# A change to a kernel

A Trainium2 kernel in raw Bass. Each change is traced through the code before it is run; then its result is given, and at the end why.

## The inputs

From the reference program:

~~~python
D_MODEL = 1024
BATCH = 1
SEQ = 256
DEPTH = 1
CHUNK = 64
D_MIX = D_MODEL
N_GROUPS = 4
GROUP_W = D_MIX // N_GROUPS
HEAD_DIM = 64
FOX_HEADS = GROUP_W // HEAD_DIM
FOX_DH = HEAD_DIM
Q_BLOCK = 128
FOX_BIAS_INIT = 2.0
GDN_HEADS = GROUP_W // HEAD_DIM
GDN_DK = HEAD_DIM
GDN_DV = HEAD_DIM
GDN_CONV = 4
HG_HEADS = GROUP_W // HEAD_DIM
HG_DK = HEAD_DIM
HG_DV = HEAD_DIM
HG_KW = HG_HEADS * HG_DK
GLA_HEADS = GROUP_W // HEAD_DIM
GLA_DV = HEAD_DIM
GLA_DK = HEAD_DIM // 2
GLA_KW = GLA_HEADS * GLA_DK
GLA_RANK = 16
GLA_NORM = 16.0
LA_BLOCK = 16
D_FF = ((8 * D_MODEL // 3 + 255) // 256) * 256
FFN_CONV = 3
EPS = 1e-6
IN_SIZES = (
    3 * GROUP_W, FOX_HEADS,
    3 * GROUP_W, GDN_HEADS, GDN_HEADS, GROUP_W,
    HG_KW, HG_KW, GROUP_W, GROUP_W,
    2 * GLA_KW, GROUP_W, GLA_RANK, GROUP_W,
)
IN_COLS = sum(IN_SIZES)
DEPTH_2 = 2
N_A_LAYERS = DEPTH_2 // 2
N_B_LAYERS = DEPTH_2 - N_A_LAYERS
CONV_WIDTH = 3
N_HEADS = 8
HEAD_DIM_2 = D_MODEL // (2 * N_HEADS)
def setup_inputs(seed=0):
    out = dict(first_inputs(seed))
    for name, value in second_inputs(seed + 1).items():
        if name != "x":
            out[name + "_2"] = value
    return out
def setup_inputs(seed=0):
    import zlib
    import numpy as np
    out = dict(_drawn_inputs(seed))
    spreads = {}
    factors = {'fox_b_f': 67.952, 'gla_b_gk': 3.324, 'ffn_conv_b': 2.87, 'g_pre_ple_2': 4.64}
    for name, (base, spread) in spreads.items():
        noise = np.random.default_rng([zlib.crc32(name.encode()), seed]).standard_normal(out[name].shape)
        drawn = base * np.exp(spread * noise) if base else spread * noise
        out[name] = jnp.asarray(drawn.astype(out[name].dtype))
    for name, factor in factors.items():
        out[name] = (out[name] * factor).astype(out[name].dtype)
    return out
~~~

## The kernel

This version passes the check below. Parts that the changes do not touch are left out, as marked.

~~~python
import math
from contextlib import ExitStack
import numpy as np
import concourse.bass as bass
from concourse import mybir
F = mybir.dt.float32
R = mybir.dt.float32r
I32 = mybir.dt.int32
ALU = mybir.AluOpType
ACT = mybir.ActivationFunctionType
AX = mybir.AxisListType.X
P = 128
TOK = 256
# ... lines 14 to 17 left out
RING = 3
# ... lines 19 to 24 left out
HEADS = 4
DH = 64
CHUNK = 64
GROUP = 256
# ... lines 29 to 38 left out
MIX_ORDER = ("small", "gdn_q", "gdn_k", "gdn_v", "hg_q", "fox_q", "fox_k", "fox_v", "hg_f", "gla_qk",
             "hg_i", "gla_v", "gdn_z", "hg_g", "gla_g")
BLOCK_OF = {n: i for i, n in enumerate(MIX_ORDER)}
CHANNEL_MAJOR = ("gdn_q", "gdn_k", "gdn_v", "hg_q", "gla_qk")
TOKM = {n: i for i, n in enumerate(("fox_q", "fox_k", "fox_v", "hg_f", "hg_i", "gla_v", "gdn_z", "hg_g", "gla_g"))}
# ... lines 44 to 47 left out
MASK = {n: i for i, n in enumerate(MASKS)}
# ... lines 49 to 56 left out
ROW, N_ROW = {}, 0
for _name, _n in (("fox_b_f", 4), ("gdn_dt", 4), ("gdn_a_log", 4), ("fox_on", 64),
                  ("gdn_on", 64), ("hg_on", 64), ("gla_on", 64), ("b_gk", 128), ("lambda", 256)):
    ROW[_name] = N_ROW
# ... lines 61 to 82 left out
def build(nc, weights, small_in, x_in, masks_in, ident_in, channel_in, row_in, w_gk_in, p_in, table_in,
          onehot_in, flip_in, out):
    bias_dram = nc.dram_tensor("bias_by_distance", (N_HEADS, N_DIST), F, kind="Internal").ap()
    with ExitStack() as ctx:
        sems = {}
        def sem(name):
            if name not in sems:
                sems[name] = ctx.enter_context(nc.semaphore(name))
            return sems[name]
# ... lines 92 to 101 left out
        row = sb("row", [P, N_ROW])
# ... lines 103 to 106 left out
        nlf_hi = sb("nlf_hi", [P, TT, HEADS], R)
        nlf_lo = sb("nlf_lo", [P, TT, HEADS], R)
        gd_hi = sb("gd_hi", [P, TT, HEADS], R)
        gd_lo = sb("gd_lo", [P, TT, HEADS], R)
        zeros_r = sb("zeros_r", [P, 512], R)
# ... lines 112 to 130 left out
        tokm = place([P, TT, len(TOKM), GROUP])
# ... lines 132 to 134 left out
        chm = place([P, 12, TOK])
# ... lines 136 to 181 left out
        a_top = place([P, 8, P])
        assert arena["at"] <= dec_at
        arena["at"] = dec_at
        a_la = place([P, 16, P])
        la_hi = rounded("la_hi", [P, TT, len(TOKM) * GROUP], tokm_at)[:, :, 0:3 * P]
        PS = ctx.enter_context(nc.psum_tensor("PS", [P, 8, 512], F))
# ... lines 188 to 227 left out
        r_1 = xn[:, 0, 768:1024]
# ... lines 229 to 236 left out
        def ch(name, j=0):
            return channel[:, PC[name] + j:PC[name] + j + 1]
        def rows(name, n):
            return row[:, ROW[name]:ROW[name] + n]
        def unit(v, n):
            return v.rearrange("p (u o) -> p u o", o=1).to_broadcast([P, v.shape[1], n])
        def units(v, n):
            return v.rearrange("p (o m) -> p o m", o=1).to_broadcast([P, n, v.shape[1]])
        def group_view(grp):
            return xn[:, :, grp * GROUP:(grp + 1) * GROUP]
        def u_of(t, h):
            return (h % 2) * 4 + t * 2 + h // 2
        def la_unit(t, h):
            return 8 * (h // 4) + u_of(t, h % 4)
# ... lines 251 to 254 left out
            at = (t * 2 + (h % 4) // 2) * CHUNK
            return PS[c * CHUNK:(c + 1) * CHUNK, 2 * (h // 4) + h % 2, at:at + CHUNK]
        def la_top_unit(h):
# ... lines 258 to 263 stand in the diff
        ALL_UNITS = [(t, h) for t in range(TT) for h in range(HEADS)]
        def th(v):
            return v.rearrange("p t h -> p (t h)")
        raw_loaded = [sem(f"raw_loaded{s}") for s in range(RING)]
# ... lines 268 to 278 left out
        def _(sp):
# ... lines 280 to 289 left out
            def weights_in(n):
                sp.wait_ge(lo_ready, n - RING + 1)
                sp.dma_start(raw[:, n % RING, :], weights[n - 1]).then_inc(raw_loaded[n % RING], 16)
            sp.dma_start(w_gk, w_gk_in).then_inc(sem("ident_and_channel"), 16)
            weights_in(3)
            sp.dma_start(row[:, :], row_in.partition_broadcast(P)).then_inc(sem("mix_inputs"), 16)
# ... lines 296 to 299 left out
            with sp.Fori(2, 1 + whole) as i:
                for s in range(RING):
                    sp.wait_ge(lo_ready, RING * i + (s - RING + 1))
# ... lines 303 to 312 left out
        def _(pool):
# ... lines 314 to 320 left out
            pool.memset(zeros_r[:, :].bitcast(F), 0.0).then_inc(once("zeros")[0], 1)
# ... lines 322 to 335 left out
        def _(pe):
            def mm(o, lhs, rhs, start=True, stop=True):
                return pe.matmul(o, lhs, rhs, start=start, stop=stop)
# ... lines 339 to 367 left out
            def add(o, lhs, rhs, start=False, stop=False):
                return pe.matmul(o, lhs, rhs, start=start, stop=stop, skip_group_check=True)
            def columns_by_chunk(p, n0, banks, operand):
                a_hi, a_lo = operand
                for k in range(KC):
                    for lo in range(2):
                        pe.wait_ge(lo_chunk if lo else hi_chunk, chunk_at(p, k))
                        for j, bank in enumerate(banks):
                            slot = (n0 + j) % RING
# ... lines 377 to 477 left out
                pe.wait_ge(sem("proj_bank_read0"), 1)
# ... lines 479 to 484 left out
                    last = mm(PS[:, 2, t * P:(t + 1) * P], gk_t[:, t * P:(t + 1) * P], w_gk)
                last.then_inc(sem("gk_projected"), 1)
# ... lines 487 to 496 stand in the diff
                    if MIX_ORDER[n] in CHANNEL_MAJOR:
                        at = k * 256 + f * P
                        ws_hi, ws_lo = w_hi[:, slot, at:at + P], w_lo[:, slot, at:at + P]
                        o = PS[:, bank, f * TOK:(f + 1) * TOK]
                        mm(o, ws_hi, h_hi[:, k, :], k == 0, False)
                        mm(o, ws_hi, h_lo[:, k, :], False, False)
                        last = mm(o, ws_lo, h_hi[:, k, :], False, k == KC - 1)
                    else:
                        at = slice(k * 256, (k + 1) * 256)
                        o = PS[:, bank, f * 256:(f + 1) * 256]
                        mm(o, h_hi[:, k, tok], w_hi[:, slot, at], k == 0, False)
                        mm(o, h_hi[:, k, tok], w_lo[:, slot, at], False, False)
                        last = mm(o, h_lo[:, k, tok], w_hi[:, slot, at], False, k == KC - 1)
                if f == 1:
                    last.then_inc(block_used, 1)
# ... lines 512 to 520 left out
            def gdn_channels():
                pe.wait_ge(*once("gdn_normed"))
                for s, v in enumerate((qn, kn, qi)):
                    w = v.rearrange("p (t c) d -> p t (c d)", t=TT)
                    for pair in range(2):
                        for t in range(TT):
                            last = pe.transpose(PS[:, s, pair * TOK + t * P:pair * TOK + (t + 1) * P],
                                                w[:, t, pair * P:(pair + 1) * P], ident[:, :])
                last.then_inc(sem("gdn_channel_major"), 1)
            def unit_of(v, t, h):
                return v[64 * (h % 2):64 * (h % 2) + 64, h // 2, t * P:(t + 1) * P]
            qn_t, kn_t, qi_t = chm[:, 0:2, :], chm[:, 2:4, :], chm[:, 4:6, :]
            bank2 = lambda b: PS[:, b:b + 2, :].rearrange("p b n -> p (b n)").rearrange("p (u n) -> p u n", n=P)
            def gdn_grams():
                pe.wait_ge(*once("gdn_copied"))
                for hh in range(2):
                    o = PS[:, 2 + hh, :]
                    add(o.rearrange("p (u n) -> p u n", n=P), exact("eye"), units(exact("gdn_add"), 4), start=True)
                    for part in (gd_hi, gd_lo):
# ... lines 540 to 547 stand in the diff
                    last = mm(bank2(6)[:, u_of(t, h), :], unit_of(kn_t, t, h), unit_of(qn_t, t, h))
                last.then_inc(once("qk_gram")[0], 1)
            def gdn_turn_decay():
                pe.wait_ge(*once("decay"))
                for u in range(8):
                    last = pe.transpose(bank2(2)[:, u, :], dec[:, u, :], ident[:, :])
                last.then_inc(once("decay_turned")[0], 1)
            def gdn_turn_m():
                pe.wait_ge(sem("m_ready"), 1)
                for u in range(8):
                    last = pe.transpose(bank2(0)[:, u, :], m_gd[:, u, :], ident[:, :])
                last.then_inc(once("m_turned")[0], 1)
            def gdn_cx(lv, g):
                pe.wait_ge(sem("inv_ready"), 2 * lv + g + 1)
                pe.wait_ge(sem("ct_ready"), 2 * lv + g + 1)
                for u in range(4 * g, 4 * g + 4):
                    last = mm(bank2(2)[:, u, :], c_t[:, u, :], inv[:, u, :])
                last.then_inc(sem("cx"), 1)
            def gdn_xcx(lv, g):
                pe.wait_ge(sem("cx_copied"), 2 * lv + g + 1)
                pe.wait_ge(sem("inv_t_ready"), 2 * lv + g + 1)
                for u in range(4 * g, 4 * g + 4):
                    if lv < 4:
                        mm(bank2(6)[:, u, :], inv_t[:, u, :], y_gd[:, u, :])
                    last = mm(bank2(0)[:, u, :], y_gd[:, u, :], inv_t[:, u, :])
                last.then_inc(sem("xcx"), 1)
            def gdn_solve():
                pe.wait_ge(sem("inv_t_ready"), 12)
# ... lines 576 to 581 stand in the diff
                last.then_inc(sem("solved"), 1)
            def gdn_state_in(c):
                t, half = divmod(c, 2)
# ... lines 585 to 589 left out
                for h in range(HEADS):
                    a = slice(64 * (h % 2), 64 * (h % 2) + 64)
                    bank, at = 3 * (h % 2), (h // 2) * DH
                    mm(PS[r, bank, at:at + DH], w_t[a, h // 2, tok], state[a, h // 2, :])
                    at += P * (1 + t)
                    last = mm(PS[r, bank, at:at + DH], qi_t[a, h // 2, tok], state[a, h // 2, :])
                last.then_inc(sem("w_state"), 1)
            def gdn_state_out(c):
# ... lines 598 to 600 left out
                for h in range(HEADS):
# ... lines 602 to 605 left out
                    last = mm(PS[r, 1, u * DH:(u + 1) * DH], a_qk[r, u_of(t, h), 64 * half:64 * half + 64], v_new[r, u, :])
                last.then_inc(sem("chunk_done"), 1)
            def fox_turn():
                pe.wait_ge(*once("fox_normed"))
                for s in range(2):
                    for pair in range(2):
                        for t in range(TT):
                            last = pe.transpose(PS[:, 6 + s, pair * TOK + t * P:pair * TOK + (t + 1) * P],
                                                tokm[:, t, s, pair * P:(pair + 1) * P], ident[:, :])
                last.then_inc(sem("fox_turned"), 1)
            def fox_logits(r):
                if r == 0:
                    pe.wait_ge(*once("fox_copied"))
                else:
                    pe.wait_ge(sem("fox_out_read"), r)
# ... lines 621 to 634 stand in the diff
            def fox_turn_probs(r):
                pe.wait_ge(sem("fox_probs"), 4 * (r + 1))
                for hh in range(2):
                    h = 2 * r + hh
                    pe.transpose(PS[:, 6 + hh, 2 * P:3 * P], probs0[:, h, :], ident[:, :])
                    for j in range(2):
                        last = pe.transpose(PS[:, 6 + hh, j * P:(j + 1) * P], probs1[:, h, j * P:(j + 1) * P], ident[:, :])
                last.then_inc(sem("fox_probs_turned"), 1)
            def fox_values(r):
                pe.wait_ge(sem("fox_probs_copied"), r + 1)
                for hh in range(2):
                    h = 2 * r + hh
                    v = lambda t: tokm[:, t, TOKM["fox_v"], h * DH:(h + 1) * DH]
                    o = PS[:, 6 + hh, 3 * P:512]
# ... lines 649 to 659 left out
            def la_exponents(k, part):
# ... lines 661 to 667 left out
                for t in range(TT):
                    first, second = MASK["e1"] + 2 * k, MASK["tri"] if k == 3 and t == 1 else MASK["e1"] + 2 * k + 1
# ... lines 670 to 675 left out
                last.then_inc(sem("hg_exps" if part == 0 else "gla_exps"), 1)
# ... lines 677 to 707 left out
            def la_all():
# ... lines 709 to 712 left out
                la_exponents(0, 1)
                project(BLOCK_OF["gdn_z"], 1)
                for lv in range(8):
# ... lines 716 to 725 stand in the diff
                pe.wait_ge(sem("proj_bank_read0"), BLOCK_OF["hg_i"] // 2 + 1)
                pe.wait_ge(sem("proj_bank_read1"), BLOCK_OF["gla_v"] // 2 + 1)
# ... lines 728 to 746 stand in the diff
            project(2, 0)
            turn_small()
            gk_product()
            project(2, 1)
            project(3, 0)
            gates()
            project(3, 1)
            project(4, 0)
            project(4, 1)
            gdn_tokens((0, 1), 1)
            project(5, 0)
            gdn_tokens((2,), 2)
            project(5, 1)
            project(6, 0)
            project(6, 1)
# ... lines 762 to 769 stand in the diff
                gdn_cx(lv, 0)
                gdn_cx(lv, 1)
                gdn_xcx(lv, 0)
                gdn_xcx(lv, 1)
            project(8, 1)
            gdn_solve()
            fox_turn()
            project(9, 0)
# ... lines 778 to 780 left out
            project(9, 1)
# ... lines 782 to 784 left out
            project(10, 0)
# ... lines 786 to 802 left out
                    pe.wait_ge(sem("group_normed"), 2)
# ... lines 804 to 807 left out
            def ffn(f, p):
                n0 = STEP[f"ffn{f}"]
                slot = lambda n: (n0 + n) % RING
# ... lines 811 to 814 left out
                def triple(n, at, pairs_done, odd, first=False):
                    bank = 6 if odd else 4
# ... lines 817 to 889 left out
            def turn_weights(h):
# ... lines 891 to 897 left out
                bank = h % 2 if h < 6 else h
# ... lines 899 to 956 left out
        def _(act):
            own, count = sem("act_own"), [0]
            def mark(ins):
                count[0] += 1
                ins.then_inc(own, 1)
# ... lines 962 to 964 left out
            def split(n, slot, lap, steady=True):
                act.wait_ge(raw_loaded[slot], 16 * lap)
                if steady:
                    act.wait_ge(block_used, n - (RING - 1))
                act.activation(w_hi[:, slot, :], raw[:, slot, :], ACT.Copy).then_inc(hi_ready, 1)
# ... lines 970 to 972 left out
            def prepare(p):
                hi = act_hi if PREP[p] == "kv" else h_hi
                for b in range(4):
                    if p == 0:
                        act.wait_ge(sem(f"x_loaded{b}"), 16)
                    for c in (2 * b, 2 * b + 1):
                        if p:
                            act.wait_ge(x_chunk, KC * (p - 1) + c + 1)
                        act.activation(hi[:, c, :], x[:, c, :], ACT.Identity, scale=ch(PREP[p], c)).then_inc(hi_chunk, 1)
# ... lines 982 to 1011 left out
            def mixed_hi(banks):
                for b in banks:
                    act.wait_ge(sem("mixed_turned"), b + 1)
                    act.activation(flat(act_hi[:, 2 * b:2 * b + 2, :]), PS[:, 4 + b, :], ACT.Copy).then_inc(sem("mixed_hi"), 1)
# ... lines 1016 to 1025 left out
            rstd_x(0, 6, (r_1, r_1_col))
            def block_hi(n):
                split(n, n % RING, n // RING + 1)
            def tokens_from(n):
                act.wait_ge(block_used, n + 1)
                for t in range(TT):
                    ins = act.activation(tokm[:, t, TOKM[MIX_ORDER[n]], :], PS[:, 4 + n % 2, t * GROUP:(t + 1) * GROUP],
                                         ACT.Copy, scale=r_1_col[:, 2 * t:2 * t + 1])
                ins.then_inc(sem(f"proj_bank_read{n % 2}"), 1)
            def gdn_last_tap(s, n):
                if s == 0:
# ... lines 1037 to 1043 stand in the diff
                act.wait_ge(sem("mix_inputs"), 32)
                act.wait_ge(sem("small_turned"), 1)
                act.activation(small.rearrange("p t n -> p (t n)"), PS[:, 1, 0:TT * SMALL], ACT.Copy) \
# ... lines 1047 to 1055 left out
            def gate_exps():
# ... lines 1057 to 1059 left out
                for hh in range(2):
# ... lines 1061 to 1072 left out
            def gdn_silu_qk():
                act.wait_ge(sem("gdn_taps"), 2)
                v = flat(chm[:, 0:4, :])
                act.activation(v, v, ACT.Silu).then_inc(sem("gdn_convolved"), 1)
            def silu_v_and_queries():
                act.wait_ge(sem("gdn_taps"), 3)
                v = flat(chm[:, 4:6, :])
                act.activation(v, v, ACT.Silu).then_inc(sem("gdn_convolved"), 1)
                act.wait_ge(sem("proj_bank_read0"), BLOCK_OF["hg_q"] // 2 + 1)
                v = flat(chm[:, 6:8, :])
                act.activation(v, v, ACT.Silu).then_inc(sem("queries_silu"), 1)
# ... lines 1084 to 1097 left out
            bank2 = lambda b: PS[:, b:b + 2, :].rearrange("p b n -> p (b n)")
            def gdn_grams():
                act.wait_ge(*once("decay_logs"))
                act.activation(flat(dec), bank2(2), ACT.Exp).then_inc(once("decay")[0], 1)
            def gdn_turn_decay():
                act.wait_ge(*once("decay_turned"))
                act.activation(flat(dec_t), bank2(2), ACT.Copy).then_inc(once("decay_t")[0], 1)
            def gdn_turn_m():
                act.wait_ge(*once("m_turned"))
                act.activation(flat(mt_gd), bank2(0), ACT.Copy).then_inc(once("mt_ready")[0], 1)
# ... lines 1108 to 1122 left out
                        .then_inc(sem("group_squares"), 1)
            def heads_rstd(k):
                act.wait_ge(sem("group_sums"), k + 1)
# ... lines 1126 to 1135 stand in the diff
                projected(act, "fox_k")
                act.activation(sq.rearrange("p (t s n) -> p t s n", t=TT, s=2), tokm[:, :, 0:2, :], ACT.Square) \
                    .then_inc(once("fox_squares")[0], 1)
            def fox_turn():
                act.wait_ge(sem("fox_turned"), 1)
                act.activation(flat(fq_t), PS[:, 6, :], ACT.Copy, scale=ch("fox_qn"))
                act.activation(flat(fk_t), PS[:, 7, :], ACT.Copy, scale=ch("fox_kn")).then_inc(once("fox_copied")[0], 1)
# ... lines 1143 to 1145 left out
            def fox_exps(r):
                act.wait_ge(sem("fox_max"), 2 * (r + 1))
                for hh in range(2):
                    h = 2 * r + hh
                    act.activation(probs0[:, h, :], PS[:, 6 + hh, 2 * P:3 * P], ACT.Exp, bias=stat[:, 24 + h:25 + h],
                                   accum_out=stat[:, 32 + h:33 + h]).then_inc(sem("fox_probs"), 1)
                    act.activation(probs1[:, h, :], PS[:, 6 + hh, 0:TOK], ACT.Exp, bias=stat[:, 28 + h:29 + h],
# ... lines 1153 to 1161 left out
            def la_turn_keys():
                act.wait_ge(sem("hg_keys_turned"), 1)
                act.activation(flat(chm[:, 9:11, :]), PS[:, 2, :], ACT.Copy).then_inc(sem("la_keys"), 1)
            def la_exps(k, part):
                tfn = lambda v: v.rearrange("p (f t n) -> p t f n", t=TT, n=P)
                slot = 2 * (k % 2)
                if part == 0:
# ... lines 1169 to 1171 left out
                    for j in range(2):
                        src = PS[:, 6:8, :].rearrange("p t (f l n) -> p t f l n", l=2, n=P)[:, :, :, j, :]
                        ins = act.activation(tfn(w_lv[:, slot + j, 0:512]), src, ACT.Exp)
                    ins.then_inc(sem("hg_exp"), 1)
                else:
                    act.wait_ge(sem("gla_exps"), k + 1)
                    src = PS[:, 6, :].rearrange("p (t l n) -> p l t n", l=2, n=P)
                    act.activation(w_lv[:, slot:slot + 2, 512:768].rearrange("p l (t n) -> p l t n", n=P), src, ACT.Exp) \
                        .then_inc(sem("level_exp"), 1)
            def la_diagonals():
                act.wait_ge(sem("hg_pairs_read"), 7)
                act.wait_ge(sem("gla_pairs_read"), 7)
                act.activation(a_la[0:CHUNK, :, 0:CHUNK], a_packed[0:CHUNK, :, :], ACT.Copy)
                act.activation(a_la[CHUNK:P, :, CHUNK:P], a_packed[CHUNK:P, :, :], ACT.Copy) \
                    .then_inc(sem("diagonals_spread"), 1)
# ... lines 1187 to 1200 left out
            tokens_from(BLOCK_OF["fox_q"])
            block_hi(7)
            tokens_from(BLOCK_OF["fox_k"])
            gdn_channels()
# ... lines 1205 to 1212 stand in the diff
            block_hi(10)
            for lv in range(5):
                gdn_cx(lv, 0)
                gdn_cx(lv, 1)
            gdn_solve()
            tokens_from(BLOCK_OF["hg_f"])
            fox_turn()
            projected(act, "hg_f")
            log_sigmoid(tokm[:, :, TOKM["hg_f"], :], 2)
# ... lines 1222 to 1227 left out
            tokens_from(BLOCK_OF["hg_i"])
# ... lines 1229 to 1232 left out
            tokens_from(BLOCK_OF["gla_v"])
# ... lines 1234 to 1238 left out
            tokens_from(BLOCK_OF["gdn_z"])
# ... lines 1240 to 1242 left out
            heads_rstd(0)
            tokens_from(BLOCK_OF["hg_g"])
            la_exps(2, 1)
# ... lines 1246 to 1256 stand in the diff
            mixed_hi((2, 3))
            block_hi(19)
            block_hi(20)
            prepare(1)
            def ffn(f, p):
                n0 = STEP[f"ffn{f}"]
                conv = PC[f"ffn_conv{f}"]
                def split_of(n_base, step, i):
                    split(n_base + step * i, n_base % RING, n_base // RING + 1 + step // RING * i)
                def last_tap(dst, src, q, half, ready):
                    for c in range(2):
# ... lines 1268 to 1270 left out
                        ins = act.activation(dst[:, c, :], src[:, c, :], ACT.Identity, scale=w, bias=b)
# ... lines 1272 to 1275 left out
                def up(q):
                    act.wait_ge(sem("gate_convolved"), q + (PAIRS * f + 1))
                    act.activation(s_gate, y_gate, ACT.Silu).then_inc(sem("gate_silu"), 1)
# ... lines 1279 to 1341 left out
            def ffn_and_ple(layer, p, q):
# ... lines 1343 to 1357 left out
                for part in range(5):
                    act.wait_ge(sem("ple_z"), 5 * layer + part + 1)
# ... lines 1360 to 1366 left out
            def product_squares(layer, q, part):
                act.wait_ge(sem("ple_product"), 5 * layer + part + 1)
# ... lines 1369 to 1375 left out
            for c in range(KC):
                act.activation(h_hi[:, c, :], x[:, c, :], ACT.Identity, scale=ch("pre_mix1", c)).then_inc(hi_chunk, 1)
# ... lines 1378 to 1385 left out
            def copy_weights(h):
# ... lines 1387 to 1389 left out
                bank = h % 2 if h < 6 else h
                act.activation(flat(at_wt[:, h % 4, :, :]), PS[:, bank, 0:384], ACT.Copy).then_inc(sem("att_copied"), 1)
# ... lines 1392 to 1469 left out
        def _(dve):
            own, count = sem("dve_own"), [0]
            def mark(ins):
                count[0] += 1
                ins.then_inc(own, 1)
# ... lines 1475 to 1482 left out
            tt, ts, stt = dve.tensor_tensor, dve.tensor_scalar, dve.scalar_tensor_tensor
            def split(n, slot):
                dve.wait_ge(hi_ready, n + 1)
                tt(w_lo[:, slot, :], raw[:, slot, :], w_hi[:, slot, :].bitcast(F), ALU.subtract).then_inc(lo_ready, 1)
# ... lines 1487 to 1489 left out
            pair = lambda b: PS[:, b, :].rearrange("p (c n) -> p c n", c=2)
# ... lines 1491 to 1495 left out
            def sum_of_x(p, dst):
# ... lines 1497 to 1501 left out
                tt(dst, dst, sq4[:, 3, :], ALU.add).then_inc(sem("x_sum"), 1)
            def mixed_lo(banks):
                for b in banks:
                    dve.wait_ge(sem("mixed_hi"), b + 1)
                    tt(act_lo[:, 2 * b:2 * b + 2, :], pair(4 + b), act_hi[:, 2 * b:2 * b + 2, :].bitcast(F), ALU.subtract) \
                        .then_inc(sem("mixed_split"), 1)
# ... lines 1508 to 1524 left out
            tt(small_t, PS[0:SMALL, 7, 0:TOK], r_1[0:SMALL, :], ALU.mult).then_inc(sem("proj_bank_read0"), 1)
# ... lines 1526 to 1544 left out
            def gate_parts():
# ... lines 1546 to 1549 left out
                mark(tt(nlf_lo[:, :, :], nlf, nlf_hi[:, :, :].bitcast(F), ALU.subtract))
                mark(tt(gd_lo[:, :, :], gd, gd_hi[:, :, :].bitcast(F), ALU.subtract))
                settle()
            def gk_logits():
                dve.wait_ge(sem("gk_projected"), 1)
                b = rows("b_gk", P).rearrange("p (o n) -> p o n", o=1).to_broadcast([P, TT, P])
                tt(la[:, :, 2, :], PS[:, 2, 0:256].rearrange("p (t n) -> p t n", t=TT), b, ALU.add) \
                    .then_inc(sem("gk_logits"), 1)
            def gk_logs():
# ... lines 1559 to 1561 left out
                link(stt(la[:, :, 2, :], la[:, :, 2, :], 0.0, s, ALU.min, ALU.subtract))
                mark(ts(la[:, :, 2, :], la[:, :, 2, :], 1.0 / 16.0, None, ALU.mult))
            def gate_products():
                dve.wait_ge(*once("gate_exps"))
                mark(tt(be_g, beta, e_g, ALU.mult))
# ... lines 1567 to 1573 stand in the diff
                dve.wait_ge(sem("gdn_last_tap"), s + 1)
# ... lines 1575 to 1581 stand in the diff
                dve.sem_inc(sem("gdn_taps"), 1)
# ... lines 1583 to 1589 stand in the diff
                stt(chm[:, 8, :], PS[:, 4 + n % 2, 0:TOK], 32.0 ** -0.5, r_1, ALU.mult, ALU.mult)
                tt(chm[:, 11, :], PS[:, 4 + n % 2, TOK:512], r_1, ALU.mult).then_inc(sem(f"proj_bank_read{n % 2}"), 1)
            def gdn_sums():
# ... lines 1593 to 1609 left out
            bank2 = lambda b: PS[:, b:b + 2, :].rearrange("p b n -> p (b n)").rearrange("p (u n) -> p u n", n=P)
            def gdn_grams():
                dve.wait_ge(*once("decay"))
                for t, h in ALL_UNITS:
                    u = u_of(t, h)
                    ins = stt(m_gd[:, u, :], bank2(0)[:, u, :], beta[:, t, h:h + 1], dec[:, u, :], ALU.mult, ALU.mult)
                ins.then_inc(sem("m_ready"), 1)
            def gdn_a_qk():
                dve.wait_ge(*once("decay_t"))
                dve.wait_ge(*once("qk_gram"))
                tt(a_qk, bank2(6), dec_t, ALU.mult).then_inc(sem("qk_gram_read"), 1)
            def gdn_first_inverse():
                dve.wait_ge(sem("m_ready"), 1)
                dve.wait_ge(*once("decay_turned"))
                for g in range(2):
                    mark(tt(half_units(inv, g), half_units(m_gd, g), units(mask("m1"), 4), ALU.mult))
                settle()
                for g in range(2):
# ... lines 1628 to 1637 stand in the diff
            def gdn_next_block(lv):
                for g in range(2):
                    dve.wait_ge(sem("cx"), 2 * lv + g + 1)
                    tt(half_units(c_t, g), half_units(mt_gd, g), units(mask(f"t{4 << lv}"), 4), ALU.mult) \
                        .then_inc(sem("ct_ready"), 1)
            def gdn_xcx(lv):
                for g in range(2):
                    dve.wait_ge(sem("xcx"), 2 * lv + g + 1)
                    if lv < 4:
                        tt(half_units(inv, g), half_units(inv, g), half_units(bank2(6), g), ALU.subtract) \
                            .then_inc(sem("inv_ready"), 1)
                    tt(half_units(inv_t, g), half_units(inv_t, g), half_units(bank2(0), g), ALU.subtract) \
# ... lines 1650 to 1675 left out
            def fox_and_gdn_norm():
# ... lines 1677 to 1681 left out
                mark(tt(v, v, rows("fox_on", DH).rearrange("p (a b d) -> p a b d", a=1, b=1).to_broadcast([P, TT, HEADS, DH]),
                        ALU.mult))
                settle()
            def gdn_gate():
                mark(tt(group_view(1), group_view(1), tokm[:, :, 6, :], ALU.mult))
                signal(sem("group_normed"), 1)
            def la_norm():
                dve.wait_ge(sem("group_rstd"), 2)
                for b in range(2):
                    src = PS[:, 6 + b, :].rearrange("p (t h d) -> p t h d", t=TT, d=DH)
                    s = stat[:, 8 + 8 * b:16 + 8 * b].rearrange("p (t h o) -> p t h o", t=TT, o=1).to_broadcast([P, TT, HEADS, DH])
                    mark(tt(by_head(group_view(2 + b)), src, s, ALU.mult))
                settle()
                v = xn[:, :, 2 * GROUP:4 * GROUP]
                mark(tt(v, v, tokm[:, :, 7:9, :].rearrange("p t g n -> p t (g n)"), ALU.mult))
                signal(sem("group_normed"), 1)
            def scale_queries():
# ... lines 1699 to 1710 stand in the diff
                mark(dve.tensor_copy(group_view(1), PS[:, 1, :].rearrange("p (t n) -> p t n", t=TT)))
                settle()
                for t in range(TT):
                    for hh in range(2):
                        v = group_view(1)[:, t, :].rearrange("p (h d) -> p h d", d=DH)[:, hh:hh + 3:2, :]
                        at = P * (1 + t)
                        ins = tt(v, v, PS[:, 3 * hh, at:at + P].rearrange("p (h d) -> p h d", d=DH), ALU.add)
# ... lines 1718 to 1762 left out
            def la_all():
# ... lines 1764 to 1782 left out
                def select(lv):
                    for hg in (True, False):
# ... lines 1785 to 1795 left out
                        else:
                            ins = dve.tensor_copy(a_top[:, 4:8, :].rearrange("p (b u) n -> p b (u n)", b=2),
# ... lines 1798 to 1803 left out
                for lv in range(8):
# ... lines 1805 to 1807 left out
                    if lv in (0, 2, 4):
                        block_lo(14 + lv // 2)
                    if lv == 1:
# ... lines 1811 to 1818 stand in the diff
            gdn_scale(0, 1)
            block_lo(3)
# ... lines 1821 to 1827 left out
            block_lo(4)
# ... lines 1829 to 1831 left out
            block_lo(5)
            gdn_taps(2, 3)
            hg_queries()
            gdn_sums()
# ... lines 1836 to 1847 stand in the diff
                gdn_xcx(lv)
                if lv == 1:
                    fox_scale()
                if lv == 3:
                    block_lo(9)
# ... lines 1853 to 1856 left out
            block_lo(10)
# ... lines 1858 to 1861 left out
            block_lo(11)
# ... lines 1863 to 1870 left out
            block_lo(12)
            fox_out(1)
            dve.sem_inc(sem("group_out"), 1)
# ... lines 1874 to 1881 stand in the diff
            mixed_lo((2, 3))
            block_lo(19)
# ... lines 1884 to 1909 left out
            def add_post(u, q, y, banks_first=False, between=None):
                scaled, done = sem("y_scaled"), [T_PARTS * q]
                dve.wait_ge(sem("y_rstd"), q + 1)
                def scale(b, half=None):
                    if half is None:
                        tt(y_scaled[b], y(b), units(r_y, 2), ALU.mult).then_inc(scaled, 1)
# ... lines 1916 to 1972 left out
            def ffn(f, p):
# ... lines 1974 to 1977 left out
                def read(z, bank, done, q, n_used):
                    dve.wait_ge(block_used, n_used)
                    tt(z, pair(bank), units(r_x[:, 0:TOK], 2), ALU.mult).then_inc(done, 1)
# ... lines 1981 to 1995 left out
                def triple(q, n_base, step, i, odd):
                    bank = 6 if odd else 4
                    split_of(n_base + 2, step, i)
                    read(z_gate, bank, sem("gate_read"), q, n_base + 1 + step * i)
                    gate(q)
                    split_of(n_base + 3, step, i)
                    read(z_up, bank + 1, sem("up_read"), q, n_base + 2 + step * i)
# ... lines 2003 to 2039 left out
            for i in range(4):
# ... lines 2041 to 2046 left out
                tt(s_gate, pair(sc_banks[i][0]), units(r_x2, 2), ALU.mult).then_inc(sem("sc_gc"), 1)
                dve.wait_ge(sem("sc_gc"), i + 1)
                dve.wait_ge(block_used, n + 2)
                tt(y_up, s_gate, pair(sc_banks[i][1]), ALU.mult).then_inc(sem("sc_product"), 1)
# ... lines 2051 to 2068 left out
            def ffn_and_ple(layer, p, q):
# ... lines 2070 to 2078 left out
                row = p + 1
# ... lines 2080 to 2087 left out
                def product(b, half=None):
                    dve.wait_ge(sem("gate_sigmoid"), 5 * layer + (b + 1 if half is None else b + half + 1))
# ... lines 2090 to 2123 left out
            def keys(j):
                idx = ATT_ORDER.index(("k", j))
                dve.wait_ge(block_used, a0 + idx + 1)
                tt(k_t[:, 2 * j:2 * j + 2, :], pair(ATT_BANK[idx]), units(r_x[:, 0:TOK], 2), ALU.mult).then_inc(sem("kq_read"), 1)
# ... lines 2128 to 2247 left out
        for part in (1, 2, 0):
# ... lines 2249 to 2278 left out
    for lv in range(6):
# ... lines 2280 to 2282 left out
    for lv in range(6):
# ... lines 2284 to 2287 left out
    for lv in range(7):
# ... lines 2289 to 2293 left out
    add = {"fox_add": c <= r, "gdn_add": same & (c <= r)}
    rows = [np.where(add[n], 0.0, NEG) if n in add else one[n] + np.zeros((P, P)) for n in MASKS]
    return np.stack(rows, axis=1).astype(np.float32)
def distance_one_hot():
    dist = 255 - np.arange(N_DIST)
    n, exact, far = 32, 16, 128
# ... lines 2300 to 2303 left out
def kernel(**inputs):
# ... lines 2305 to 2307 left out
    row = np.concatenate([a["fox_b_f"][0], a["gdn_dt_bias"][0], a["gdn_a_log"][0],
# ... lines 2309 to 2324 left out
~~~

## The check

Each version is built for the chip and then run in the instruction-level simulator with its race detector on. The run must end, and the outputs must be finite and agree with the reference within bounds. A version can fail by a data race, a semaphore race, a deadlock, NaN or inf, wrong values, a read of memory that it has not written, or a refusal by the build. The simulator fills memory that was never written with NaN and refuses most reads of bytes that still belong to an earlier tile.

## Change 1, to the kernel above

~~~diff
--- before.py
+++ after.py
@@ -258,6 +258,8 @@
             return 4 * (h // 4) + (h % 2) * 2 + (h % 4) // 2
         def half_units(v, g):
             return v[:, 4 * g:4 * g + 4, :]
+        def bank_of_block(n):
+            return {3: 7, 4: 6}.get(n, 4 + n % 2)
         def projected(engine, what):
             n = BLOCK_OF[what]
             engine.wait_ge(sem(f"proj_bank_read{n % 2}"), n // 2 + 1)
@@ -487,10 +489,10 @@
             def exact(name):
                 return level_masks[:, MASK[name], :]
             def project(n, f):
-                slot, bank = n % RING, 4 + n % 2
+                slot, bank = n % RING, bank_of_block(n)
                 if f == 0:
                     block_ready(n)
-                    if n > 2:
+                    if n > 4:
                         pe.wait_ge(sem(f"proj_bank_read{n % 2}"), n // 2)
                 tok = slice(f * P, (f + 1) * P)
                 for k in range(KC):
@@ -540,8 +542,9 @@
                         g = part[:, :, hh:hh + 3:2].rearrange("p t (h o) -> p t h o", o=1).to_broadcast([P, TT, 2, P])
                         add(o.rearrange("p (t h n) -> p t h n", t=TT, n=P), exact("blk_tri"), g)
                 for t, h in ALL_UNITS:
+                    mm(bank2(0)[:, u_of(t, h), :], unit_of(kn_t, t, h), unit_of(kn_t, t, h))
+                for t, h in ALL_UNITS:
                     u = u_of(t, h)
-                    mm(bank2(0)[:, u, :], unit_of(kn_t, t, h), unit_of(kn_t, t, h))
                     last = add(bank2(2)[:, u, :], ngd[:, t, h:h + 1].to_broadcast([P, P]), mask("blk_tri"))
                 last.then_inc(once("decay_logs")[0], 1)
                 for t, h in ALL_UNITS:
@@ -576,6 +579,8 @@
                 for t, h in ALL_UNITS:
                     m, u = u_of(t, h), t * HEADS + h
                     mm(PS[:, 2, u * DH:(u + 1) * DH], inv_t[:, m, :], vb[:, u, :])
+                for t, h in ALL_UNITS:
+                    m, u = u_of(t, h), t * HEADS + h
                     a = 64 * (h % 2)
                     at = (h // 2) * TOK + t * P
                     last = mm(PS[a:a + 64, 3, at:at + P], kbg[:, u, :], inv_t[:, m, :])
@@ -621,14 +626,15 @@
                 tri3 = level_masks[:, MASK["tri"]:MASK["tri"] + 3, :].rearrange("p a n -> p (a n)")
                 for hh in range(2):
                     h = 2 * r + hh
+                    o = PS[:, 6 + hh, 0:3 * P]
+                    for part in (nlf_hi, nlf_lo):
+                        add(o, part[:, 0, h:h + 1].to_broadcast([P, P]), tri3, start=part is nlf_hi)
+                        add(o[:, P:TOK], part[:, 1, h:h + 1].to_broadcast([P, P]), exact("tri"))
+                    add(o[:, P:3 * P].rearrange("p (u n) -> p u n", n=P), exact("eye"), units(exact("fox_add"), 2))
+                for hh in range(2):
                     a = slice(64 * hh, 64 * hh + 64)
                     q, k = fq_t[a, r, :], fk_t[a, r, :]
                     o = PS[:, 6 + hh, 0:3 * P]
-                    add(o, zeros_r[:, 0:P], zeros_r[:, 0:3 * P], start=True)
-                    add(o[:, P:3 * P].rearrange("p (u n) -> p u n", n=P), exact("eye"), units(exact("fox_add"), 2))
-                    for part in (nlf_hi, nlf_lo):
-                        add(o, part[:, 0, h:h + 1].to_broadcast([P, P]), tri3)
-                        add(o[:, P:TOK], part[:, 1, h:h + 1].to_broadcast([P, P]), exact("tri"))
                     add(o[:, 0:TOK], q[:, P:TOK], k)
                     last = add(o[:, TOK:3 * P], q[:, 0:P], k[:, 0:P])
                 last.then_inc(sem("fox_logits"), 1)
@@ -716,10 +722,10 @@
                     if lv < 6:
                         la_exponents(lv // 2 + 1, lv % 2)
                     la_pairs(lv)
-                    if lv in (0, 1):
-                        project(BLOCK_OF["hg_g"], lv)
-                    if lv in (3, 4):
-                        project(BLOCK_OF["gla_g"], lv - 3)
+                    if lv in (0, 2):
+                        project(BLOCK_OF["hg_g"], lv // 2)
+                    if lv in (5, 6):
+                        project(BLOCK_OF["gla_g"], lv - 5)
             def la_out():
                 src = lambda h, t: tokm[:, t, TOKM["hg_i"] if h < 4 else TOKM["gla_v"], (h % 4) * DH:(h % 4 + 1) * DH]
                 o = lambda h, t: PS[:, 6 + h // 4, t * 256 + (h % 4) * DH:t * 256 + (h % 4 + 1) * DH]
@@ -728,19 +734,17 @@
                 pe.wait_ge(sem("hg_pairs_read"), 8)
                 pe.wait_ge(sem("gla_pairs_read"), 8)
                 pe.wait_ge(sem("diagonals_spread"), 1)
-                for bank in (6, 7):
-                    pe.matmul(PS[:, bank, :], zeros_r[:, 0:P], zeros_r[:, :], start=True, stop=False, skip_group_check=True)
                 for h in range(8):
                     for t in range(TT):
-                        pe.matmul(o(h, t), a_la[:, la_unit(t, h), :], src(h, t), start=False, stop=False,
-                                  skip_group_check=True)
+                        add(o(h, t), a_la[:, la_unit(t, h), :], src(h, t), h % 4 == 0 and t == 0)
                 pe.wait_ge(sem("group_normed"), 1)
+                projected(pe, "hg_g")
+                projected(pe, "gla_g")
                 turn_mixed((0, 1))
                 for h in range(8):
                     if h % 4 == 0:
                         pe.wait_ge(sem("hg_pairs_read" if h == 0 else "gla_pairs_read"), 9)
-                    last = pe.matmul(o(h, 1), a_top[:, la_top_unit(h), :], src(h, 0), start=False, stop=True,
-                                     skip_group_check=True)
+                    last = add(o(h, 1), a_top[:, la_top_unit(h), :], src(h, 0), False, True)
                 last.then_inc(sem("la_out"), 1)
             first_columns()
             mean_of_x(0, 6, sum_1, True)
@@ -762,8 +766,8 @@
             gdn_channels()
             project(7, 0)
             gdn_grams()
+            gdn_turn_decay()
             project(7, 1)
-            gdn_turn_decay()
             gdn_turn_m()
             project(8, 0)
             for lv in range(5):
@@ -1037,7 +1041,7 @@
                     act.wait_ge(sem("ident_and_channel"), 48)
                 act.wait_ge(sem("gdn_scaled"), s + 1)
                 for f in range(2):
-                    ins = act.activation(chm[:, 2 * s + f, :], PS[:, 4 + n % 2, f * TOK:(f + 1) * TOK], ACT.Identity,
+                    ins = act.activation(chm[:, 2 * s + f, :], PS[:, bank_of_block(n), f * TOK:(f + 1) * TOK], ACT.Identity,
                                          scale=ch("gdn_conv", 3 * 6 + 2 * s + f))
                 ins.then_inc(sem("gdn_last_tap"), 1)
             def gates():
@@ -1126,10 +1130,11 @@
                 s = stat[:, 8:24]
                 link(act.activation(s, s, ACT.Ln, scale=1.0 / DH, bias=eps[:, :]))
                 act.activation(s, s, ACT.Exp, scale=-0.5).then_inc(sem("group_rstd"), 1)
-            def silu_gates():
-                projected(act, "hg_g")
-                projected(act, "gla_g")
-                act.activation(tokm[:, :, 6:9, :], tokm[:, :, 6:9, :], ACT.Silu).then_inc(sem("gates_silu"), 1)
+            def silu_gates(first, n):
+                for what in ("gdn_z", "hg_g", "gla_g")[first:first + n]:
+                    projected(act, what)
+                v = tokm[:, :, 6 + first:6 + first + n, :]
+                act.activation(v, v, ACT.Silu).then_inc(sem("gates_silu"), 1)
                 act.preload_act_table_set(TABLES)
             def fox_squares():
                 projected(act, "fox_q")
@@ -1205,8 +1210,8 @@
             block_hi(8)
             fox_squares()
             gdn_grams()
+            gdn_turn_decay()
             tokens_from(BLOCK_OF["fox_v"])
-            gdn_turn_decay()
             gdn_turn_m()
             rstd16("fox_sums", "fox_rstd", 1.0 / DH)
             block_hi(9)
@@ -1246,11 +1251,12 @@
             block_hi(16)
             la_exps(3, 0)
             la_exps(3, 1)
+            silu_gates(0, 2)
+            la_diagonals()
             tokens_from(BLOCK_OF["gla_g"])
-            silu_gates()
-            la_diagonals()
+            mixed_hi((0, 1))
+            silu_gates(2, 1)
             block_hi(17)
-            mixed_hi((0, 1))
             heads_squares(1)
             heads_rstd(1)
             block_hi(18)
@@ -1567,7 +1573,7 @@
                 signal(sem("gk_read"), 1)
             def gdn_scale(s, n):
                 dve.wait_ge(block_used, n + 1)
-                tt(pair(4 + n % 2), pair(4 + n % 2), units(r_1, 2), ALU.mult).then_inc(sem("gdn_scaled"), 1)
+                tt(pair(bank_of_block(n)), pair(bank_of_block(n)), units(r_1, 2), ALU.mult).then_inc(sem("gdn_scaled"), 1)
             def gdn_taps(s, n):
                 if s == 0:
                     dve.wait_ge(sem("ident_and_channel"), 48)
@@ -1575,7 +1581,7 @@
                 for d in range(1, 4):
                     for f in range(2):
                         dst = chm[:, 2 * s + f, d:TOK]
-                        mark(stt(dst, PS[:, 4 + n % 2, f * TOK:(f + 1) * TOK - d], ch("gdn_conv", (3 - d) * 6 + 2 * s + f),
+                        mark(stt(dst, PS[:, bank_of_block(n), f * TOK:(f + 1) * TOK - d], ch("gdn_conv", (3 - d) * 6 + 2 * s + f),
                                  dst, ALU.mult, ALU.add))
                     settle()
                 signal(sem(f"proj_bank_read{n % 2}"), 1)
@@ -1583,7 +1589,7 @@
             def hg_queries():
                 n = BLOCK_OF["hg_q"]
                 dve.wait_ge(block_used, n + 1)
-                tt(chm[:, 6:8, :], pair(4 + n % 2), units(r_1, 2), ALU.mult).then_inc(sem(f"proj_bank_read{n % 2}"), 1)
+                tt(chm[:, 6:8, :], pair(bank_of_block(n)), units(r_1, 2), ALU.mult).then_inc(sem(f"proj_bank_read{n % 2}"), 1)
             def gla_queries_and_keys():
                 n = BLOCK_OF["gla_qk"]
                 dve.wait_ge(block_used, n + 1)
@@ -1628,10 +1634,12 @@
                     tt(half_units(inv, g), units(ident[:, :], 4), half_units(inv, g), ALU.subtract) \
                         .then_inc(sem("inv_ready"), 1)
             def gdn_first_turned():
-                dve.wait_ge(sem("qk_gram_read"), 1)
                 dve.wait_ge(*once("mt_ready"))
                 for g in range(2):
                     tt(half_units(c_t, g), half_units(mt_gd, g), units(mask("t2"), 4), ALU.mult).then_inc(sem("ct_ready"), 1)
+                gdn_a_qk()
+                dve.wait_ge(sem("qk_gram_read"), 1)
+                for g in range(2):
                     link(tt(half_units(inv_t, g), half_units(mt_gd, g), units(mask("t1"), 4), ALU.mult))
                     tt(half_units(inv_t, g), units(ident[:, :], 4), half_units(inv_t, g), ALU.subtract) \
                         .then_inc(sem("inv_t_ready"), 1)
@@ -1699,12 +1707,12 @@
                 dve.wait_ge(sem("queries_silu"), 1)
                 mark(ts(chm[:, 6:8, :], chm[:, 6:8, :], DH ** -0.5, None, ALU.mult))
                 settle()
-            def gate_gains():
-                dve.wait_ge(sem("gates_silu"), 1)
-                gains = row[:, ROW["gdn_on"]:ROW["gdn_on"] + 3 * DH].rearrange("p (g o d) -> p g o d", g=3, o=1)
+            def gate_gains(first, n):
+                dve.wait_ge(sem("gates_silu"), 1 if first == 0 else 2)
+                gains = row[:, ROW["gdn_on"] + first * DH:ROW["gdn_on"] + (first + n) * DH].rearrange("p (g o d) -> p g o d", g=n, o=1)
                 for t in range(TT):
-                    v = tokm[:, t, 6:9, :].rearrange("p g (h d) -> p g h d", d=DH)
-                    mark(tt(v, v, gains.to_broadcast([P, 3, HEADS, DH]), ALU.mult))
+                    v = tokm[:, t, 6 + first:6 + first + n, :].rearrange("p g (h d) -> p g h d", d=DH)
+                    mark(tt(v, v, gains.to_broadcast([P, n, HEADS, DH]), ALU.mult))
                 settle()
             def gdn_out():
                 dve.wait_ge(sem("chunk_done"), 4)
@@ -1811,8 +1819,8 @@
                         heads_sums(0)
                     if lv == 3:
                         fox_and_gdn_norm()
-                    if lv == 6:
-                        gate_gains()
+                    if lv == 5:
+                        gate_gains(0, 2)
                         gdn_gate()
             def block_lo(n):
                 split(n, n % RING)
@@ -1836,12 +1844,11 @@
             block_lo(6)
             gdn_norms()
             block_lo(7)
+            block_lo(8)
             gdn_grams()
-            block_lo(8)
             gdn_first_inverse()
-            gdn_a_qk()
+            gdn_first_turned()
             fox_sums()
-            gdn_first_turned()
             for lv in range(5):
                 if lv < 4:
                     gdn_next_block(lv)
@@ -1874,8 +1881,9 @@
             la_clear()
             block_lo(13)
             la_all()
+            mixed_lo((0, 1))
+            gate_gains(2, 1)
             block_lo(17)
-            mixed_lo((0, 1))
             heads_sums(1)
             la_norm()
             block_lo(18)
~~~

### Trace

1. The hunks, in order.
 - `bank_of_block`: block 3 -> bank 7, block 4 -> bank 6, others 4 + n%2.
 - `project`: bank from that map; the wait on `proj_bank_read{n%2}` >= n//2 now starts at n = 5.
 - PE `gdn_grams`: gram matmuls (banks 0-1) split from the decay adds (banks 2-3).
 - PE `gdn_solve`: bank 2 matmuls first, then bank 3.
 - `fox_logits`: zero matmul removed; the group starts with `nlf_hi` over 3*P columns; banks 6, 7.
 - PE `la_all`: hg_g projections at lv 0 and 2, gla_g at lv 5 and 6.
 - `la_out`: zero matmuls removed, start flag on h%4==0, t==0; `projected(pe, ...)` waits added before `turn_mixed((0, 1))`.
 - PE, ACT: `gdn_turn_decay` moved earlier.
 - ACT/DVE: bank map used in last tap, scale, taps, `hg_queries`.
 - ACT `silu_gates(first, n)` split; tail order changed.
 - DVE: `gdn_first_turned` absorbs `gdn_a_qk`; `gate_gains` split; `block_lo(8)` and `mixed_lo((0, 1))` moved.

2. Bank map, semaphores. MIX_ORDER gives small 0, gdn_q 1, gdn_k 2, gdn_v 3, hg_q 4, fox_q 5, fox_k 6, fox_v 7, hg_f 8. Parity 0 increments come from small 0, gdn_k 2, hg_q 4; parity 1 from 1, 3, 5. Block 5 uses bank 5, last used by block 1, and waits `proj_bank_read1` >= 2, which is after block 3's taps. Block 6 uses bank 4, last used by block 2, and waits read0 >= 3, after hg_q. Both close with a margin. The counts stay in block order because the DVE runs taps 1, 2, 3 and then `hg_queries`.

3. Does block 3 on bank 7 meet another user? `tt(small_t, PS[0:SMALL, 7, 0:TOK], r_1...)` shows small columns in bank 7, read by the DVE, incrementing read0 to 1. PE order is `project(2, 1)`, `project(3, 0)`, with `turn_small` and `gk_product` before them; `turn_small` holds `pe.wait_ge(sem("proj_bank_read0"), 1)`. So bank 7's small read is complete before block 3 writes. That line closes it.

4. Block 4 on bank 6. `mean_of_x(0, 6, sum_1, True)` and `rstd_x(0, 6, (r_1, r_1_col))` use bank 6. ACT reads the mean-square result there, perhaps in both a row form and a column form. `small_t` uses `r_1` and its increment leads to read0 = 1, so the row part of the rstd was read by then. The column part `r_1_col` is read out by ACT in lines left out. Then `gates()` stands on the PE between `project(3, 0)` and `project(4, 0)`; its bank is not printed. `sem("small_turned")` waits before reading `PS[:, 1, ...]`, and `gk_product` writes bank 2. `gates` may use bank 3 or others; the ACT `gate_exps` lines are left out. ACT `block_hi(4)` follows `rstd_x` on ACT's in-order queue, and `block_ready(4)` needs that split, so reads by ACT issued before it are finished.

5. Later users of banks 6 and 7. `gdn_tokens((0, 1), 1)` and `gdn_tokens((2,), 2)` have unprinted banks. `project(4, 1)` comes before them. If the first were in banks 6/7 it would need block 3 read. It turns `chm` channels, which exist only after `gdn_taps` for s = 0, 1, while block 3 (s = 2) may still be unread. Other places put the token products in lower banks such as 0-3, but lines 512-520 are left out, so nothing is concluded. The head sums of those are unseen as well. In `gdn_grams`, `qk_gram` writes banks 6-7 after `gdn_copied`, which follows `gdn_norms` on the DVE, itself after `gdn_taps(2, 3)` and `hg_queries`. Those banks are therefore read.

6. DVE tap reads: ACT reads bank 7 for the last tap after `gdn_scaled`, and DVE taps wait `gdn_last_tap` >= s + 1. The shared names keep all four accesses on the same bank. Does `gla_queries_and_keys`, still `4 + n % 2` with n = 9, agree? `bank_of_block(9)` = 5 = 4 + 9%2. `tokens_from(n)` covers n >= 5. Agreed.

7. PE `gdn_grams` split. The previous `start` on each bank 0-1 unit belongs to complete single matmuls, so clearing bits is harmless. Bank 2-3 adds rely on the bits set by the `eye` matmul with start=True, untouched between. `m_ready` consumes bank 0-1 after `decay`, which follows `decay_logs`, incremented by the last add; matmuls finish in program order, so the grams are done.

8. `gdn_turn_decay` ahead of `project(7, 1)`. It waits `decay` (ACT `gdn_grams`) and writes banks 2-3, which ACT has read. ACT `gdn_grams` comes after `block_hi(8)` and `fox_squares`. `block_hi(8)` waits `block_used` >= 6, done with block 5. `fox_squares` needs fox_q and fox_k, done with block 6. No cycle. ACT `gdn_turn_decay` then waits `decay_turned`, which the PE gives before `project(7, 1)`. `tokens_from(fox_v)` waits `block_used` >= 8, from `project(7, 1)`, which waits for nothing new. `gdn_turn_m` waits `m_ready`: DVE `block_lo(8)` waits `hi_ready` >= 9, given before ACT `gdn_grams`. Does `block_lo(8)` overwrite a slot still in use? Slot 2 was used by block 5, and `block_hi(8)` waited for it. Closed.

9. DVE `gdn_first_turned`. `mt_ready` needs `m_turned`, from PE `gdn_turn_m`, which needs only `m_ready`. Then `c_t` is written; `ct_ready` lets PE `gdn_cx` write banks 2-3 units. ACT reads bank 2-3 for `dec_t`. `gdn_cx(0, 0)` needs `ct_ready` >= 1 and `inv_ready` >= 1; ACT signals `mt_ready` after the `dec_t` activation on its strict FIFO, and its wait on `m_turned` shows nothing about completion of the previous one. But ACT's `decay_t` copy of banks 2-3 is issued earlier with `tokens_from(7)` and `mt_gd` activations between. Previously `c_t` came after `qk_gram_read`, hence after `decay_t`, which gave an explicit order. Now the chain to `gdn_cx` is `ct_ready` <- `mt_ready` <- the ACT copy of bank 0, later on ACT's in-order queue. Is in-order completion enough? The Trainium skill states ScalarE's queue is strict FIFO; for same-engine data hazards it asks for a wait, but a later instruction's completion after three intermediate activations implies the earlier read is complete.

10. `gdn_xcx(0, ·)` writes banks 6-7, read by `a_qk`. It waits `inv_t_ready` >= 1, which follows `gdn_a_qk` and `dve.wait_ge(sem("qk_gram_read"), 1)`. This closes. `inv_t` is a different place from `m_gd`; whether `a_qk` shares space with `c_t` or `mt_gd` is in omitted placements. `fox_sums` on the DVE moved after it; ACT's `rstd16("fox_sums", ...)` follows `gdn_turn_m`, so it waits on a thing the DVE reaches once `mt_ready` is given. No cycle.

11. `gdn_solve`: banks 2 and 3 separated, same operands and addresses. Each is one finished matmul, so start in bank 3's quadrants harms no open sum.

12. `fox_logits`. First `add` with start writes o[0:384] with bits set; `nlf_hi` part t=0 against `tri3`. Next `add(o[:, P:TOK], ...)` accumulates, then `nlf_lo` without start, then the `eye` add over P:3P, then q·k over 0:256 and 256:384. All targets lie inside the started range. Rows are 128. Mixed dtypes within one bank are allowed; the removed matmul was also R. Adding -NEG last keeps masked entries hugely negative; order only rounds differently. Masked values are added before q·k in both forms. Unmasked entries have eye·0.

13. `la_out`. For h=0,t=0 start clears bank 6's bits over all four quadrants and writes columns 0-63; later h/t matmuls find clear bits and overwrite, then `a_top` adds. h=4 does this for bank 7. The output is 128 partitions, so the region is complete. Every column is written by some (h, t). Correct sums.

14. `turn_mixed((0, 1))` writes PS banks 4 and 5, per `PS[:, 4 + b, :]`. hg_g n=13 is bank 5, gla_g n=14 is bank 4; `projected` on both waits for the ACT reads. `group_normed` no longer implies gla_g was read, and the new waits supply it. ACT `tokens_from(gla_g)` precedes `mixed_hi((0, 1))`. `mixed_turned` >= 1, 2 comes after `diagonals_spread` and `group_normed` >= 1. DVE reaches `gdn_gate` at lv 5 after `gate_gains(0, 2)` needing `gates_silu` >= 1; ACT gives that after `la_exps(3, 1)`, `gla_exps` >= 4. PE emits `la_exponents(3, 1)` at lv = 5, before `la_pairs(5)`.

15. Does DVE at lv 5 block PE at a point before `la_exponents(3, 1)`? The exponents precede `la_pairs(5)`, which may wait on DVE products for lv 5, themselves before or after the lv 5 tail. Exponent k=3 banks 6-7 need only ACT `level_exp`/`hg_exp`. ACT's `silu_gates(0, 2)` needs gdn_z and hg_g, block 13 projected at lv 0 and 2. `block_hi(16)` waits `block_used` >= 14, given by hg_g f=1 at lv 2. Earlier ACT `tokens_from(hg_g)` stands before `la_exps(2, 1)`, `gla_exps` 3, emitted on the PE at lv = 3, after lv 2. No cycle. DVE `block_lo(16)` at lv 4 needs `block_hi(16)`, satisfied by `block_used` 14.

16. ACT `la_diagonals` now precedes `tokens_from(gla_g)`: it needs `hg_pairs_read` >= 7, DVE levels -1 to 5; PE's `project(gla_g)` at lv 5, 6 needs `proj_bank_read0` >= 7, from gdn_z (n=12), already read. `la_diagonals` waits on the DVE's lv 5 selects, which wait on no gla_g item and come before `gate_gains(0, 2)`. `a_packed` reads need all lower levels, unchanged.

17. `silu_gates(2, 1)` writes `tokm[:, :, 8:9]`. DVE `gate_gains(2, 1)` waits `gates_silu` >= 2 and `la_norm` follows, after `settle()`. `mixed_lo((0, 1))` waits `mixed_hi`. The ROW slices: gdn_on, hg_on, gla_on are consecutive, 64 each; first=2 gives gla_on. `fox_on` precedes `gdn_on`, matching tokm 6, 7, 8. For n = 1, `p (g o d)` gives g=1, o=1, d=64. The `v` view has shape [P, 2, 256] at t; `rearrange` is legal.

18. `la_hi` aliases tokm at `tokm_at`, columns 0:3P, i.e. tokm indices 0 and 1 half; not gates. `act_hi` for `mixed_hi` is now written earlier relative to `block_hi(17)` only. `block_hi(17)` waits `block_used` >= 15, from gla_g. PE `turn_mixed((0, 1))` needs no block 17. PE's next projections use blocks 15 and up, after `la_out`. DVE `block_lo(17)` follows gains. No cycle.

19. Weighing. No printed line fails. The riskiest access is block 3 and 4 projections into banks 7 and 6, closed for bank 7 by `pe.wait_ge(sem("proj_bank_read0"), 1)` and for bank 6 by ACT's order through `block_ready(4)`; the remaining doubt is the unprinted banks of `gates` and `gdn_tokens`. The second is `gdn_cx` over banks 2-3, ordered through `mt_ready`. The forecast is a pass.

Verdict before the run: it passes the check (chance of passing: 77 in 100).

### Result

The version passed the check. It also gave the right result on a Trainium2 chip.

## Why change 1 passed

A near version failed with a data race:

~~~text
PsumBankConflict: PSUM bank conflict (core 0): PE WRITE(PS) and the earlier Activation READ(PS) both use PSUM bank 4, partitions 0-31, and nothing orders them: the earlier instruction is Activation instruction #133 and engine PE is only synchronized with Activation instructions through #131.
Prior Instruction I-6968 : ACT Activation out=[dt.float32@arena_set+8064:[[24312, 128], [1, 256]]] in=[dt.float32@PS_set+2304:[[4096, 128], [1, 256]], 0, dt.float32@xn_set+1794:[[2048, 128], [1, 1]], 0] func=ActivationFunctionType.Copy  update:S[proj_bank_read0]++1
[cut]
~~~

From that version to this one:

~~~diff
--- before.py
+++ after.py
@@ -739,4 +739,6 @@
                         add(o(h, t), a_la[:, la_unit(t, h), :], src(h, t), h % 4 == 0 and t == 0)
                 pe.wait_ge(sem("group_normed"), 1)
+                projected(pe, "hg_g")
+                projected(pe, "gla_g")
                 turn_mixed((0, 1))
                 for h in range(8):
~~~

The change loosened the order between ACT's reads of the gate banks and the PE's `turn_mixed((0, 1))`. Printed uses put its outputs in banks 4 and 5 (`PS[:, 4 + b, :]`). Block 14, gla_g, is also projected into bank 4.

In the kernel before the change, `silu_gates` waited for both hg_g and gla_g. `gate_gains` waited for `gates_silu`, and `gdn_gate` then signalled `group_normed`. The PE's wait on `group_normed` therefore covered the gla_g read. Now `gate_gains(0, 2)` needs only gdn_z and hg_g, and ACT runs `la_diagonals()` before `tokens_from(BLOCK_OF["gla_g"])`. Neither `group_normed` nor `diagonals_spread` covers that read.

The near version lacked the two `projected` lines. Its message names ACT #133, a Copy from `PS_set+2304` (4 * 512 + 256, the t = 1 half of bank 4) that updates `proj_bank_read0`, with the PE synchronized only through #131. #131 is likely the second `la_diagonals` copy, just before the two reads of `tokens_from`.

`projected(pe, "gla_g")` waits for `proj_bank_read0` >= 8, which that read signals. The hg_g line, `proj_bank_read1` >= 7, repeats what `group_normed` already gives.

The rule, from the message and the PSUM page of the Trainium skill: two engines' accesses to one bank and quadrant must be ordered, reads included.

The trace in hindsight. The forecast was right. Step 14 decided it: `group_normed` no longer implies the gla_g read, and the new waits supply that. Step 9 "after three intermediate activations": two lie between, and the third is the `mt_gd` copy that signals. Step 12 "Adding -NEG last": the mask value is NEG, and q·k is added last. Step 17 "The `v` view has shape [P, 2, 256]": for first = 2, n = 1 it is [P, 1, 256]. Step 18 "relative to `block_hi(17)` only": `mixed_hi((0, 1))` now also precedes the Silu of the gla_g gate, `silu_gates(2, 1)`.

Steps 4, 5 and 10 rested on left-out lines: `gates`, `gdn_tokens`, the column rstd read and arena placements. For the tested inputs the pass settles those doubts in the simulator, and the correct chip run showed no harm from them.

To carry over. When a signal is split so that it fires after fewer reads, recount which PSUM bank reads it still implies for every engine waiting on it. Check that each later writer of those banks waits for the last read itself, or for a signal that implies it.
